# A change to a kernel

A Trainium2 kernel in raw Bass. Each change is traced through the code before it is run; then its result is given, and at the end why.

## The inputs

From the reference program:

~~~python
D_MODEL = 1024
BATCH = 1
SEQ = 512
DEPTH = 1
DEC_BATCH = 8
DEC_SEQ = 4
PAST_LEN = 4096
PAGE_SIZE = 128
HEAD_DIM = 64
NSA_HEADS = 8
NSA_KV_GROUPS = 2
NSA_REP = NSA_HEADS // NSA_KV_GROUPS
NSA_N_BRANCH = 3
CMP_BLOCK = 32
CMP_STRIDE = 16
CMP_SPAN = CMP_BLOCK // CMP_STRIDE
CMP_HIDDEN = 128
SEL_BLOCK = 64
N_SEL = 16
NSA_WINDOW = 512
BLOCKS_PER_PAGE = PAGE_SIZE // SEL_BLOCK
DIL_CONFIGS = ((128, 1), (512, 4), (2048, 16))
N_DIL_GROUPS = 3
DIL_HEADS = 8
SGU_CHUNK = 128
SGU_GROUPS = 8
SGU_WIDTH = SGU_GROUPS * HEAD_DIM
D_FF = 4 * D_MODEL
N_BRANCHES = 3
NSA_Q_W = NSA_HEADS * HEAD_DIM
NSA_KV_W = NSA_KV_GROUPS * HEAD_DIM
DIL_W = DIL_HEADS * HEAD_DIM
COL_SPLITS = (NSA_Q_W, 2 * NSA_N_BRANCH * NSA_KV_W, NSA_N_BRANCH * NSA_HEADS, 3 * N_DIL_GROUPS * DIL_W, 2 * SGU_WIDTH, N_BRANCHES * D_MODEL)
D_IN = sum(COL_SPLITS)
SPLIT_POINTS = tuple(int(c) for c in np.cumsum(COL_SPLITS)[:-1])
BLOCK_Q = 128
SEL_Q_BLOCK = 32
FORCED_SCORE = 1e4
RMS_EPS = 1e-6
~~~

The reference program's inputs, by name, type and shape:

~~~text
x_prompt: float32 [1, 512, 1024]
x_sample: float32 [8, 4, 1024]
cache_cmp_kv: float32 [320, 1, 128, 2, 2, 64]
cache_sel_kv: float32 [320, 1, 128, 2, 2, 64]
cache_win_kv: float32 [8, 1, 512, 2, 2, 64]
cache_dil1_kv: float32 [8, 1, 128, 2, 8, 64]
cache_dil2_kv: float32 [8, 1, 512, 2, 8, 64]
cache_dil3_kv: float32 [8, 1, 2048, 2, 8, 64]
page_table: int32 [8, 32]
norm_mix_g: float32 [1, 1024]
w_in: float32 [1, 1024, 10008]
cmp_pe: float32 [1, 2, 32, 64]
cmp_w1: float32 [1, 2, 2048, 128]
cmp_b1: float32 [1, 2, 128]
cmp_w2: float32 [1, 2, 128, 64]
sgu_ln_g: float32 [1, 512]
sgu_ln_b: float32 [1, 512]
sgu_w: float32 [1, 8, 128, 128]
sgu_b: float32 [1, 8, 128]
w_branch_a: float32 [1, 512, 1024]
w_branch_b: float32 [1, 512, 1024]
w_branch_c: float32 [1, 512, 1024]
w_out: float32 [1, 1024, 1024]
norm_mlp_g: float32 [1, 1024]
w_up: float32 [1, 1024, 4096]
w_down: float32 [1, 4096, 1024]
norm_final_g: float32 [1024]
~~~

## The kernel

This version passes the check below. Parts that the changes do not touch are left out, as marked.

~~~python
from contextlib import ExitStack
import numpy as np
import concourse.bass as bass
from concourse import mybir
F32 = mybir.dt.float32
I32 = mybir.dt.int32
ALU = mybir.AluOpType
ACT = mybir.ActivationFunctionType
AX = mybir.AxisListType
P = 128
D = 1024
KD = D // P
SEQ = 512
B = 8
S = 4
NS = B * S
# ... lines 17 to 29 left out
JJ = 8
HID = 128
# ... lines 32 to 42 left out
UNIT = KD * P
# ... lines 44 to 49 left out
C_MC = C_HEAD
C_M4 = C_MC + 512
C_M16 = C_M4 + 512
# ... lines 53 to 56 left out
C_END = C_TRI + P
# ... lines 58 to 67 left out
def shape_constants():
# ... lines 69 to 73 left out
    for at, d in ((C_MC, 1), (C_M4, 4), (C_M16, 16)):
# ... lines 75 to 123 left out
def weight_stream(w_in, w_a, w_b, w_c, w_out, w_up, w_down):
    w = np.zeros((N_UNITS, P, UNIT), np.float32)
# ... lines 126 to 139 left out
    for i in range(4):
        w[U_V + i] = v[:, 2 * i:2 * i + 2].reshape(P, UNIT)
# ... lines 142 to 147 left out
    for f in range(12):
# ... lines 149 to 152 left out
        w[U_BR + f] = np.concatenate([cols(br[f % 3], c) for c in two], 1).reshape(P, UNIT)
    for j in range(8):
        w[U_OUT + j] = cols(w_out, P * j + np.arange(P))[:, [0, 2, 4, 6, 1, 3, 5, 7]].reshape(P, UNIT)
    for j in range(32):
        unit(U_UP + j, w_up, P * j + np.arange(P))
    for j in range(8):
        m = cols(w_down, P * j + np.arange(P))
        for q in range(4):
            k = 8 * q + np.array([0, 2, 4, 6, 1, 3, 5, 7])
            w[U_DN + 8 * (j // 2) + 2 * q + j % 2] = m[:, k].reshape(P, UNIT)
    return w
def sample_caches(cmp, sel, win, dil):
    n = len(cmp)
    out = {
        "cmp_pages": cmp.reshape(n, 4, 2, JJ, 2, 2, G, DH).transpose(0, 5, 4, 7, 2, 6, 3, 1
# ... lines 168 to 183 left out
class Chain:
    def __init__(self, eng, sem):
        self.eng, self.sem, self.n, self.base, self.per = eng, sem, 0, 0, 0
    def on(self, eng):
        self.eng = eng
# ... lines 189 to 196 left out
    def wait(self):
        at = self.base + self.n
        hold(self.eng, self.sem, at)
# ... lines 200 to 207 left out
def hold(eng, sem, value):
    if not isinstance(value, int):
        eng.wait_ge(*MET)
    eng.wait_ge(sem, value)
def trunk(nc, t):
    ctx = ExitStack()
    with ctx:
        def sb(name, shape, stack=ctx, dt=F32):
            return stack.enter_context(nc.sbuf_tensor(name, shape, dt))
        def sem(name):
            return ctx.enter_context(nc.semaphore(name))
        banks = [ctx.enter_context(nc.psum_tensor(f"bank{i}", [P, 512], F32)) for i in range(8)]
        con = sb("con", [P, C_END])
# ... lines 221 to 228 left out
        qkS = sb("qkS", [P, 4, 9, NS])
        bgate = sb("bgate", [P, 2, 3])
        ident = con[:, C_ID:C_ID + P]
        ones = con[:, C_ONE:C_ONE + P]
# ... lines 233 to 246 left out
        def bulk_copies(eng, n):
            for name, b in bulk[sent["n"]:sent["n"] + n]:
# ... lines 249 to 251 left out
                if sent["n"] and sent["n"] % 2 == 0:
                    eng.wait_ge(sm["bulk_done"], 16 * sent["n"])
                m = {"dil3": 73, "dil2": 16, "dil1": 4, "win": 4}[name]
                eng.dma_start(
# ... lines 256 to 266 left out
        def unit_landed(eng, u, turn=0, per=0):
            hold(eng, w_landed[u % RING], turn * (per // RING * 16) + 16 * (u // RING + 1))
# ... lines 269 to 274 left out
        w1 = sb("w1", [P, 2, 16, HID], pc)
# ... lines 276 to 287 left out
        wr = sb("wring", [P, RING, UNIT], pR)
# ... lines 289 to 321 left out
        s_gexp = sem("gate_tanh")
        s_gate = sem("gate_ready")
        s_uo = sem("u_ready")
        s_vz = sem("v_bank_ready")
        s_vz_read = sem("v_rows_scaled")
        s_gel0 = sem("v_rows_squared")
        s_xg = sem("input_weighted")
        s_rr = sem("deviations_turned")
        s_gel1 = sem("gelu_square")
        s_gel2 = sem("gelu_inner")
        s_gel3 = sem("gelu_tanh")
        s_ln = sem("ln_centred")
        s_lnv = sem("ln_squares_summed")
        s_std = sem("ln_deviation")
        s_v_ready = sem("v_ready")
        s_ws = sem("spatial_weights_ready")
        s_mix = sem("mixed_ready")
        s_rows = sem("gate_rows_landed")
        s_scr = sem("scratch_written")
        s_sgl = sem("sgu_landed")
        s_cw = sem("cmp_weights_landed")
        s_stat = sem("rows_written")
        def squares_pe(pe, k):
            pe.wait_ge(sm["sq_ready"], k + 1)
            for hf in range(2):
                last = pe.matmul(banks[hf][:, 0:HT], ones, sq(k)[:, HT * hf:HT * hf + HT],
                                 start=(k == 0), stop=(k == KD - 1))
            if k == KD - 1:
                last.then_inc(sm["ss_ready"], 1)
        ROWS = (NI,) + tuple(range(NI))
        def rows_of(i):
            return P if i < NI else NS
        def v_bank(i):
            return banks[4 + i] if i < NI else banks[3]
        def v_product(pe, i, k):
            m = rows_of(i)
            return pe.matmul(v_bank(i)[0:m, :], xT[:, k, i * P:i * P + m],
                             ring_slot(wr, U_V + k // 2)[:, (k % 2) * 512:(k % 2) * 512 + 512],
                             start=(k == 0), stop=(k == KD - 1))
        def t_tile(pe, wr, u, n, turn=0, per=0, m=P):
            unit_landed(pe, u, turn, per)
            w = ring_slot(wr, u)
            for k in range(KD):
                pe.matmul(banks[n % 2][0:m, 0:HT], w[:, k * P:k * P + m], hT[:, k, 0:HT],
                          start=(k == 0), stop=(k == KD - 1))
            for k in range(KD):
                last = pe.matmul(banks[2 + n % 2][0:m, 0:HT], w[:, k * P:k * P + m],
                                 hT[:, k, HT:NT], start=(k == 0), stop=(k == KD - 1))
            return last
        def mix_bank(n):
            return banks[(1, 4, 5, 0)[n]]
        CHUNKS = 4 * B
        CHUNKS_FIRST = 4
        NBLOCKS = 32
        cx_even = (wr[:, 2:4, :].rearrange("p u n -> p (u n)"), row[:, 0:2 * UNIT])
# ... lines 377 to 382 stand in the diff
            eng.wait_ge(s_xl[c % 2 if c // 2 % 2 == 0 else 2], 256 * (c // 4 + 1))
        def page_of(page, v):
            return t["cmp_pages"][bass.ds(page, 1), v, :, :].rearrange("o p n -> (o p) n")
        def load_even(sp, q, v):
            for i in range(16):
                if i % 8 == 0:
                    pages = page_numbers(mybir.EngineType.SP, q // 2 * PAGES + 16 * (q % 2) + i, 8)
                sp.dma_start(cx_even[v][:, P * i:P * i + P], page_of(pages[i % 8], v)
                             ).then_inc(s_xl[v], 16)
        def load_odd(sp, q):
            for i in range(16):
                if i % 8 == 0:
                    pages = page_numbers(mybir.EngineType.SP, q // 2 * PAGES + 16 * (q % 2) + i, 8)
                sp.dma_start(cx_odd[:, :, P * i:P * i + P],
                             t["cmp_pages"][bass.ds(pages[i % 8], 1), :, :, :].rearrange(
                                 "o v p n -> p (o v) n")).then_inc(s_xl[2], 16)
        with nc.Block() as block:
            @block.sync
            def _(sp):
                sp.dma_start(con[:, 0:C_HEAD], t["con"][:, 0:C_HEAD]).then_inc(sm["const_landed"], 16)
                sp.dma_start(norm_g[:, :, :], t["norm_g"]).then_inc(sm["const_landed"], 16)
                for k in range(KD):
                    sp.dma_start(xT[:, k, :], t["xT"][:, k, :]).then_inc(x_landed[k], 16)
                    if k in (0, 3):
                        load_units(sp, wr, k // 3, 1)
                load_units(sp, wr, 2, RING - 2)
                sp.dma_start(con[:, C_HEAD:C_M4], t["con"][:, C_HEAD:C_M4]).then_inc(s_sgl, 16)
                sp.dma_start(con[:, C_M1:], t["con"][:, C_M1:]).then_inc(s_sgl, 16)
                sp.dma_start(row[:, R_SGU:], t["row"][:, R_SGU:]).then_inc(s_sgl, 16)
                sp.dma_start(ln_gb[:, 0, :], t["ln_g"].to_broadcast([P, 512])
                             ).then_inc(s_sgl, 16)
                sp.dma_start(ln_gb[:, 1, :], t["ln_b"].to_broadcast([P, 512])
                             ).then_inc(s_sgl, 16)
                sp.dma_start(wsT[:, :, :], t["wsT"]).then_inc(s_sgl, 16)
                sp.dma_start(ws4[:, :, :], t["ws4"]).then_inc(s_sgl, 16)
                for hh in range(2):
                    sp.dma_start(bs[hh * DH:hh * DH + DH, :, :],
                                 t["bs"][hh:hh + 1].to_broadcast([DH, 4, P + NS])).then_inc(s_sgl, 16)
                sp.dma_start(pt[:, :], t["page_table"]).then_inc(s_sgl, 16)
                load_units(sp, wr, RING, U_DIL - RING)
                sp.dma_start(w1[:, :, :, :], t["w1"]).then_inc(s_cw, 16)
                sp.dma_start(w2[:, :, :], t["w2"]).then_inc(s_cw, 16)
                sp.dma_start(pe_t[:, :, :], t["pe_t"]).then_inc(s_cw, 16)
                sp.dma_start(b1[:, :], t["b1"]).then_inc(s_cw, 16)
                sp.wait_ge(s_ws, 1)
                sp.wait_ge(sm["w_used"], 16)
                load_even(sp, 0, 0)
                sp.wait_ge(s_t_read, 14)
                sp.wait_ge(s_t_readS, 10)
                sp.dma_start(t["kvT"], kvT[:, :, :]).then_inc(sm["out_done"], 16)
                sp.dma_start(t["kvS"], kvS[:, :, :]).then_inc(sm["out_done"], 16)
                load_even(sp, 0, 1)
                sp.wait_ge(s_v_ready, NI + 1)
                sp.dma_start(t["sgu_v"], vn[0:NS, NI, :]).then_inc(sm["out_done"], 16)
                sp.wait_ge(s_tr_read, 4)
                for g in range(G):
                    sp.dma_start(t["scr_gate"][:, g].rearrange("b s r c -> b s (r c)"),
                                 gate_s[:, 12 * g:12 * g + 12]).then_inc(s_scr, 16)
                sp.dma_start(t["scr_v"], newn[:, 0:2, :]).then_inc(s_scr, 16)
            @block.gpsimd
# ... lines 443 to 448 stand in the diff
                for k in range(KD):
                    act.wait_ge(x_landed[k], 16)
                    act.activation(sq(k), xT[:, k, :], ACT.Square).then_inc(sm["sq_ready"], 1)
                act.wait_ge(sm["const_landed"], 32)
                act.wait_ge(sm["ss_ready"], 1)
                for hf in range(2):
                    last = act.activation(rstd[:, HT * hf:HT * hf + HT], banks[hf][:, 0:HT], ACT.Sqrt,
                                          scale=1.0 / D, bias=con[:, C_EPS:C_EPS + 1])
                last.then_inc(sm["std_ready"], 1)
                def a_half(n):
                    act.wait_ge(sm["w_used"], n + 5)
                    dst = qaT[:, n, :] if n < 4 else kvT[:, n - 8, :]
                    act.activation(dst[:, 0:HT], banks[n % 2][:, 0:HT], ACT.Copy).then_inc(s_t_read, 1)
                for i, at in enumerate(ROWS):
                    m = rows_of(at)
                    act.wait_ge(s_vz_read, i + 1)
                    if i:
                        act.wait_ge(s_lnv, i)
                    act.activation(tmp[0:m, 0:512], vn[0:m, at, :], ACT.Square).then_inc(s_gel0, 1)
                    act.wait_ge(s_gel2, i + 1)
                    act.activation(tmp2[0:m, 0:512], tmp2[0:m, 0:512], ACT.Tanh,
                                   scale=GELU_C).then_inc(s_gel3, 1)
                    act.wait_ge(s_ln, i + 1)
                    act.activation(tmp[0:m, 0:512], vn[0:m, at, :], ACT.Square,
                                   accum_out=var[0:m, at:at + 1]).then_inc(s_lnv, 1)
                    if i >= 2:
                        a_half(i - 2)
                a_half(3)
                for n in range(4):
                    act.wait_ge(sm["w_used"], 9 + n)
                    if n:
                        act.wait_ge(s_uo, n)
                    else:
                        act.wait_ge(s_lnv, NI + 1)
                    bP, bS = banks[n % 2], banks[2 + n % 2]
                    act.activation(uT[:, n, 0:HT], bP[:, 0:HT], ACT.Copy)
                    act.activation(uT[:, n, HT:NT], bS[:, 0:HT], ACT.Copy)
                    act.activation(tmp[:, 0:HT], bP[:, 0:HT], ACT.Square)
                    act.activation(tmp[:, HT:NT], bS[:, 0:HT], ACT.Square).then_inc(s_t_read, 1)
                    act.wait_ge(s_gel2, 6 + n)
                    act.activation(tmp2[:, :], tmp2[:, :], ACT.Tanh, scale=GELU_C).then_inc(s_gel3, 1)
                act.activation(var[:, :], var[:, :], ACT.Sqrt, scale=1.0 / 512,
                               bias=con[:, C_EPS + 1:C_EPS + 2]).then_inc(s_std, 1)
                for n in range(8, 14):
                    a_half(n)
                act.wait_ge(sm["w_used"], 19)
                act.activation(gate_t[:, 0:HT], banks[0][0:24, 0:HT], ACT.Tanh, scale=0.5)
                act.activation(gate_t[:, HT:NT], banks[2][0:24, 0:HT], ACT.Tanh,
                               scale=0.5).then_inc(s_t_read, 1)
            @block.vector
            def _(dve):
                ch = dve_chain.on(dve)
                dve.wait_ge(sm["const_landed"], 32)
                ch.count(dve.memset(var[:, :], 1.0))
                for k in range(KD):
# ... lines 504 to 532 left out
                for i, at in enumerate(ROWS):
# ... lines 534 to 550 left out
                    dve.tensor_scalar(v, v, mean[0:m, 0:1], None, ALU.subtract).then_inc(s_ln, 1)
# ... lines 552 to 572 left out
                for h in range(8):
                    dve.tensor_tensor(wsT[:, h, :], wsT[:, h, :], con[:, C_TRI:C_TRI + P], ALU.mult)
# ... lines 575 to 658 left out
                        last = pe.transpose(banks[6 + j][:, i * P:i * P + P],
                                            kvT[:, kv, i * P:i * P + P], ident)
                last.then_inc(s_tr_ready, 1)
                pe.wait_ge(s_ws, 1)
                pe.wait_ge(s_v_ready, NI + 1)
                for n in range(4):
                    if n == 3:
                        pe.wait_ge(s_t_read, 15)
                        pe.wait_ge(s_tr_read, 2)
                        for j, kv in enumerate((3, 5, 4, 5)):
                            pe.transpose(banks[6][0:NS, j * P:j * P + P], kvS[:, kv, :], ident)
                        pe.wait_ge(s_gate, 1)
                        for i in range(NI + 1):
                            m = rows_of(i)
                            last = pe.transpose(banks[7][0:m, i * 24:i * 24 + 24],
                                                gate_t[:, i * P:i * P + m], ident[0:24, 0:24])
                        last.then_inc(s_tr_ready, 1)
                    for c in range(NI + 1):
                        m = rows_of(c)
                        for hh in range(2):
                            h = 2 * n + hh
                            r = slice(hh * DH, hh * DH + DH)
                            dst = mix_bank(n)[r, c * P:c * P + P] if c < NI \
                                else banks[3][r, n * NS:n * NS + NS]
                            w = wsT[:, h, :] if c < NI else ws4[:, h, :]
                            last = pe.matmul(dst, vn[0:m, c, h * DH:h * DH + DH], w, start=True,
                                             stop=True)
                    last.then_inc(s_mix, 1)
        p1.close()
        s_bias = sem("cmp_bias_ready")
        s_cx = sem("cmp_rows_ready")
        s_hid = sem("cmp_hidden_summed")
        s_c1 = sem("cmp_first_half")
        s_c2 = sem("cmp_joined")
        s_c3 = sem("cmp_square")
        s_c4 = sem("cmp_inner")
        s_c5 = sem("cmp_tanh")
        s_c6 = sem("cmp_gelu")
        s_ck = sem("cmp_kv_summed")
        s_ckr = sem("cmp_kv_ready")
        s_sc = sem("scores_ready")
        s_sread = sem("scores_read")
        s_mx = sem("maxima_ready")
        s_exp = sem("exp_ready")
        s_prob = sem("probs_ready")
        s_tp = sem("group_ready")
        s_ptc = sem("group_copied")
        p2 = ExitStack()
        SEGP = SEQ // 16
        cxp = sb("cxp", [P, 2, JJ, 2 * SEGP + 2], p2)
        hidp = sb("hidp", [HID, 2, G, SEGP], p2)
        sqp = sb("sqp", [HID, 2, G, SEGP], p2)
        kcP = sb("kcP", [P, NC_P], p2)
        vcP = sb("vcP", [NC_P, P], p2)
        hid = sb("hid", [HID, 2, 2, G, NSEG + 2], p2)
# ... lines 714 to 722 stand in the diff
        s_hi = sem("cmp_hidden_inner")
        s_ht = sem("cmp_hidden_tanh")
        s_ho = sem("cmp_hidden_ready")
        def hidden_pe(pe, kv):
            if kv:
                pe.wait_ge(s_c2, 1)
            for hf in range(2):
                for jj in range(JJ):
                    last = pe.matmul(banks[4 + hf][:, 0:2 * SEGP + 2], w1[:, kv, 8 * hf + jj, :],
                                     cxp[:, kv, jj, :], start=(jj == 0), stop=(jj == JJ - 1))
            last.then_inc(s_hid, 1)
        def second_pe(pe):
            pe.wait_ge(s_c6, 2)
            for g in range(G):
                pe.matmul(banks[4][g * DH:g * DH + DH, 0:NC_P], w2[:, 0, :], hidp[:, 0, g, 0:NC_P],
                          start=True, stop=True)
            for g in range(G):
                last = pe.matmul(banks[5][0:NC_P, g * DH:g * DH + DH], hidp[:, 1, g, 0:NC_P],
                                 w2[:, 1, :], start=True, stop=True)
            last.then_inc(s_ck, 1)
        def bias_dve(dve, ch, kv):
            dve.wait_ge(s_hid, kv + 1)
            x = bias[:, kv:kv + 1]
            ch.link(dve.tensor_tensor(x, banks[4][:, 2 * SEGP:2 * SEGP + 1], b1[:, kv:kv + 1],
                                      ALU.add))
            dve.tensor_tensor(x, x, banks[5][:, 2 * SEGP + 1:2 * SEGP + 2],
                              ALU.add).then_inc(s_bias, 1)
        def hidden_act(act, kv):
            act.wait_ge(s_bias, kv + 1)
            act.activation(hidp[:, kv, :, :],
                           banks[4][:, 0:2 * SEGP].rearrange("p (g s) -> p g s", g=G),
                           ACT.Identity, bias=bias[:, kv:kv + 1]).then_inc(s_c1, 1)
            act.wait_ge(s_c2, kv + 1)
            act.activation(sqp[:, kv, :, 0:NC_P], hidp[:, kv, :, 0:NC_P], ACT.Square).then_inc(s_c3, 1)
        def tanh_act(act, kv):
            act.wait_ge(s_c4, kv + 1)
            x = sqp[:, kv, :, 0:NC_P]
            act.activation(x, x, ACT.Tanh, scale=GELU_C * GELU_A).then_inc(s_c5, 1)
        def join_dve(dve, kv):
            dve.wait_ge(s_c1, kv + 1)
            h = hidp[:, kv, :, 0:NC_P]
            dve.tensor_tensor(h, h, banks[5][:, 0:2 * SEGP].rearrange(
                "p (g s) -> p g s", g=G)[:, :, 1:SEGP], ALU.add).then_inc(s_c2, 1)
        def inner_dve(dve, kv):
            h, q = hidp[:, kv, :, 0:NC_P], sqp[:, kv, :, 0:NC_P]
            dve.wait_ge(s_c3, kv + 1)
            dve.scalar_tensor_tensor(out=q, in0=q, scalar=1.0 / GELU_A, in1=h, op0=ALU.add,
                                     op1=ALU.mult).then_inc(s_c4, 1)
        def outer_dve(dve, kv):
            h, q = hidp[:, kv, :, 0:NC_P], sqp[:, kv, :, 0:NC_P]
            dve.wait_ge(s_c5, kv + 1)
            dve.scalar_tensor_tensor(out=h, in0=q, scalar=1.0, in1=h, op0=ALU.add,
                                     op1=ALU.mult).then_inc(s_c6, 1)
        PAIRS = [(r, i) for i in range(NI - 1, -1, -1) for r in range(R)]
        def pair(n):
            r, i = PAIRS[n]
            return r, i, P * (i + 1)
        FIRST_GROUP2 = [0]
        for n in range(len(PAIRS)):
            FIRST_GROUP2 += [FIRST_GROUP2[-1] + PAIRS[n][1] + 3 + (n % 2 == 1)]
        GROUPS2 = FIRST_GROUP2[-1]
        def projects(n, last):
            return n % 2 == 1 and (n == len(PAIRS) - 1) == last
        def group2_at(n, kind, k=0):
            if kind == "project":
                return FIRST_GROUP2[n + 1] - 1 if projects(n, True) else FIRST_GROUP2[n]
            return FIRST_GROUP2[n] + projects(n, False) + {"flip": k, "sum": PAIRS[n][1] + 2}[kind]
        def group2_free_pe(pe, n):
            if n >= 2:
                pe.wait_ge(s_ptc, n - 1)
        def tiles2(n):
            return att[:, 2560 * (n % 2):2560 * (n % 2) + 2560].rearrange("p (h c) -> p h c", h=2)
        flat_b = obT[:, :, :].rearrange("p t q -> p (t q)")
        flipped = [flat_b[:, 0:1024], flat_b[:, 1024:2048]]
        flipped_c = [att[:, 5120:5248], att[:, 5248:5376]]
        class Parts:
            def __init__(self):
                self.n, self.left = 0, 3 * CHUNKS_FIRST
            def step(self):
                self.left = min(6, 3 * CHUNKS - self.n)
            def take(self, n=None):
                n = self.left if n is None else min(n, self.left)
# ... lines 805 to 823 stand in the diff
                kv = c % 2
                if part == 0:
                    chunk_landed(pe, c)
# ... lines 827 to 835 stand in the diff
                    w, rows = ((w1[:, kv, jj, :], x[:, :, 1, :, jj, :]),
                               (w1[:, kv, JJ + jj, :], x[:, :, 0, :, jj, :]),
                               (w_diff[kv][:, P * jj:P * jj + P], d[:, :, :, jj, :]))[part]
                    last = pe.matmul(
                        banks[6 + c % 2][:, P * part:P * part + P].rearrange(
                            "p (g a m) -> p g a m", g=G, m=4),
                        w, rows.rearrange("p a g m -> p g a m"), start=(jj == 0), stop=(jj == JJ - 1))
                if part == 2:
                    last.then_inc(s_x, 1)
        def chunk_blocks(c, shift):
            b, h, kv = c // 4, c // 2 % 2, c % 2
            at = 1 + P * h - shift
            return hid[:, b % 2, kv, :, at:at + P].rearrange("p g (m e) -> p g m e", e=2)
        def chunk_product(c, part):
            return banks[6 + c % 2][:, P * part:P * part + P].rearrange("p (g m) -> p g m", g=G)
        def both(x):
            return x.unsqueeze(3).to_broadcast([P, G, 64, 2])
        def parts_act(act, parts):
            for n in parts:
                c = n // 3
                if n % 3 < 2:
                    continue
                b = c // 4
                act.wait_ge(s_x, c + 1)
                if c % 4 == 0 and b >= 2:
                    act.wait_ge(s_tp, group2_at(2 * b - 3, "project") + 1)
                act.activation(chunk_blocks(c, 0), both(chunk_product(c, 0)), ACT.Identity,
                               bias=bias[:, c % 2:c % 2 + 1]).then_inc(s_xe, 1)
        def parts_dve(dve, ch, parts):
            for n in parts:
                c = n // 3
                if n % 3 < 2:
                    continue
                dve.wait_ge(s_xe, c + 1)
                even = chunk_blocks(c, 0)[:, :, :, 0]
# ... lines 871 to 876 stand in the diff
            if b or kv:
                act.wait_ge(s_ho, 2 * b + kv)
            act.activation(hsq[:, :, 0:NC_S], hid[:, b % 2, kv, :, 1:1 + NC_S],
                           ACT.Square).then_inc(s_hs, 1)
        def inner_unit_dve(dve, n, kv):
            b = n // 2
            q = hsq[:, :, 0:NC_S]
            dve.wait_ge(s_hs, 2 * b + kv + 1)
            dve.scalar_tensor_tensor(out=q, in0=q, scalar=1.0 / GELU_A,
                                     in1=hid[:, b % 2, kv, :, 1:1 + NC_S],
                                     op0=ALU.add, op1=ALU.mult).then_inc(s_hi, 1)
        def tanh_unit_act(act, n, kv):
            b = n // 2
            act.wait_ge(s_hi, 2 * b + kv + 1)
            act.activation(hsq[:, :, 0:NC_S], hsq[:, :, 0:NC_S], ACT.Tanh,
                           scale=GELU_C * GELU_A).then_inc(s_ht, 1)
        def outer_unit_dve(dve, n, kv):
            b = n // 2
            h = hid[:, b % 2, kv, :, 1:1 + NC_S]
            dve.wait_ge(s_ht, 2 * b + kv + 1)
            dve.scalar_tensor_tensor(out=h, in0=hsq[:, :, 0:NC_S], scalar=1.0, in1=h, op0=ALU.add,
                                     op1=ALU.mult).then_inc(s_ho, 1)
        def project_pe(pe, n):
            b, at = n // 2, group2_at(n, "project")
            bank = banks[4 + at % 2]
            pe.wait_ge(s_ho, 2 * b + 2)
            group2_free_pe(pe, at)
            h = hid[:, b % 2]
            for g in range(G):
                pe.matmul(bank[g * DH:g * DH + DH, 0:NC_S], w2[:, 0, :], h[:, 0, g, 1:1 + NC_S],
                          start=True, stop=True)
            for c, m in enumerate((P, NC_S - P)):
                for g in range(G):
                    to = 256 + c * P + g * DH
                    last = pe.matmul(bank[0:m, to:to + DH], h[:, 1, g, 1 + c * P:1 + c * P + m],
                                     w2[:, 1, :], start=True, stop=True)
            last.then_inc(s_tp, 1)
        def project_act(act, n):
            b, at = n // 2, group2_at(n, "project")
            bank = banks[4 + at % 2]
            act.wait_ge(s_tp, at + 1)
            act.activation(kc[:, b, 0:NC_S], bank[:, 0:NC_S], ACT.Copy, scale=0.5)
            act.activation(vc[:, b, 0, :], bank[:, 256:256 + P], ACT.Copy, scale=0.5)
            act.activation(vc[0:P - 1, b, 1, :], bank[0:P - 1, 256 + P:512], ACT.Copy,
                           scale=0.5).then_inc(s_ptc, 1)
        def scores2_ab_pe(pe, n):
            r, i, w = pair(n)
            if n:
                pe.wait_ge(s_sread, 2 * n)
            for m, kv in ((0, 2), (2, 4)):
                for hh in range(2):
                    p = slice(hh * DH, hh * DH + DH)
                    last = pe.matmul(banks[m + hh][:, 0:w], qaT[p, r, i * P:i * P + P], kvT[p, kv, 0:w],
                                     start=True, stop=True)
            last.then_inc(s_sc, 1)
# ... lines 932 to 999 left out
        def mask2_ab_dve(dve, ch, n):
            r, i, w = pair(n)
            T = tiles2(n)
            causal = con[:, C_MC + 384 - P * i:C_MC + 512]
# ... lines 1004 to 1010 left out
        def max2_dve(dve, ch, n):
# ... lines 1012 to 1018 left out
            mask = con[:, C_CMP + 32 * i:C_CMP + 32 * i + NC_P]
# ... lines 1020 to 1026 left out
            ch.wait()
            ch.link(dve.tensor_reduce(m[:, :, 0], T[:, :, 2 * w:2 * w + NC_P], AX.X, ALU.max))
            dve.tensor_scalar(att_m[:, n % 2, :], att_m[:, n % 2, :], -SCALE, None,
                              ALU.mult).then_inc(s_mx, 2)
        def exp2_act(act, n):
            r, i, w = pair(n)
            T = tiles2(n)
            act.wait_ge(s_mx, 2 * n + 2)
            for hh in range(2):
                for k, (at, c) in enumerate(((2 * w, NC_P), (0, w), (w, w))):
                    x = T[:, hh, at:at + c]
                    last = act.activation(x, x, ACT.Exp, scale=SCALE,
                                          bias=att_m[:, n % 2, 3 * hh + k:3 * hh + k + 1],
                                          accum_out=att_d[:, n % 2, 3 * hh + k:3 * hh + k + 1])
                last.then_inc(s_exp, 1)
        def norm2_dve(dve, ch, n):
            r, i, w = pair(n)
            T, d = tiles2(n), att_d[:, n % 2, :]
            d3 = d.rearrange("p (h k) -> p h k", h=2)
            dve.wait_ge(s_exp, 2 * n + 2)
            valid = con[:, C_CMV + 32 * i:C_CMV + 32 * i + NC_P]
            ch.count(dve.tensor_tensor(T[:, 0, 2 * w:2 * w + NC_P], T[:, 0, 2 * w:2 * w + NC_P], valid,
                                       ALU.mult))
            ch.link(dve.tensor_tensor(T[:, 1, 2 * w:2 * w + NC_P], T[:, 1, 2 * w:2 * w + NC_P], valid,
                                      ALU.mult))
            ch.link(dve.tensor_reduce(d3[:, :, 0], T[:, :, 2 * w:2 * w + NC_P], AX.X, ALU.add))
            ch.link(dve.tensor_scalar(d3[:, :, 0], d3[:, :, 0], 1e-30, None, ALU.max))
            ch.link(dve.reciprocal(d, d))
            gates = gate_n[:, i, :].rearrange("p (h r k) -> p h r k", h=2, r=R)[:, :, r, :]
            ch.link(dve.tensor_tensor(d3, d3, gates, ALU.mult))
            for hh in range(2):
                if hh:
                    for g in range(2):
                        x = T[:, g, 2 * w:2 * w + NC_P]
                        ch.count(dve.tensor_scalar(x, x, d[:, 3 * g:3 * g + 1], None, ALU.mult))
                for k in range(2):
                    x = T[:, hh, w * k:w * k + w]
                    ins = dve.tensor_scalar(x, x, d[:, 3 * hh + 1 + k:3 * hh + 2 + k], None, ALU.mult)
                    if k == 0:
                        ch.count(ins)
                    else:
                        ins.then_inc(s_prob, 1)
        with nc.Block() as block:
            @block.sync
            def _(sp):
                for q in range(1, CHUNKS // 2):
                    if q % 2:
                        if q >= 3:
                            sp.wait_ge(s_x, 2 * q - 2)
                        load_odd(sp, q)
                    else:
                        for v in range(2):
                            sp.wait_ge(s_x, 2 * q - 3 + v)
                            load_even(sp, q, v)
                sp.wait_ge(s_x, CHUNKS)
# ... lines 1082 to 1093 stand in the diff
                for i in range(2):
# ... lines 1095 to 1102 stand in the diff
            def _(act):
                fill = Parts()
                for kv in range(2):
                    hidden_act(act, kv)
                for kv in range(2):
                    tanh_act(act, kv)
                parts_act(act, fill.take(6))
                act.wait_ge(s_ck, 1)
                act.activation(kcP[:, :], banks[4][:, 0:NC_P], ACT.Copy, scale=0.5)
                act.activation(vcP[:, :], banks[5][0:NC_P, 0:P], ACT.Copy, scale=0.5).then_inc(s_ckr, 1)
                parts_act(act, fill.take(3))
                exp2_act(act, 0)
                parts_act(act, fill.take())
                for n in range(len(PAIRS)):
                    r, i, w = pair(n)
                    fill.step()
                    if n % 2 == 0:
                        square_act(act, n, 0)
                    parts_act(act, fill.take(1 if i == 3 else 2))
                    if projects(n, False):
                        project_act(act, n)
                    for k in range(i + 1):
                        flip2_act(act, n, k)
                        parts_act(act, fill.take(1))
                    flip2_c_act(act, n)
                    parts_act(act, fill.take(1))
                    if n % 2 == 0:
                        tanh_unit_act(act, n, 0)
                    if n + 1 < len(PAIRS):
                        exp2_act(act, n + 1)
                    if n % 2 == 0:
                        square_act(act, n, 1)
                    values2_act(act, n)
                    if n % 2 == 0:
                        tanh_unit_act(act, n, 1)
                    parts_act(act, fill.take())
                    if projects(n, True):
                        project_act(act, n)
            @block.vector
            def _(dve):
                ch = dve_chain.on(dve)
                fill = Parts()
                dve.wait_ge(s_cw, 64)
                ch.count(dve.memset(hid[:, :, :, :, 0:1], 0))
                for kv in range(2):
                    for g in range(G):
                        for j2 in range(2):
                            src = kvT[g * DH:g * DH + DH, kv, :].rearrange(
                                "p (a s j t) -> p t a j s", a=SEQ // P, s=8, t=2)[:, j2]
                            dst = cxp[j2 * DH:j2 * DH + DH, kv, :, SEGP * g:SEGP * g + SEGP]
                            ch.count(dve.tensor_copy(dst.rearrange("p j (a s) -> p a j s", s=8), src))
                    dve.tensor_copy(cxp[:, kv, :, 2 * SEGP:2 * SEGP + 2],
                                    pe_t[:, kv, :].rearrange("p (f j) -> p j f", f=2)).then_inc(s_cx, 1)
                mask2_ab_dve(dve, ch, 0)
                for kv in range(2):
# ... lines 1158 to 1168 left out
                for n in range(len(PAIRS)):
# ... lines 1170 to 1187 left out
                    elif n < 8:
                        out, x, y = (("T1", "T3", "B11"), ("T2", "B22", "T1"), ("T3", "B22", "T3"),
                                     ("T4", "B21", "T2"))[n // 2]
                        ch.link(dve.tensor_tensor(HH[out], HH[x], HH[y], ALU.subtract))
                    parts_dve(dve, ch, fill.take())
            @block.tensor
            def _(pe):
                fill = Parts()
                scores2_ab_pe(pe, 0)
                pe.wait_ge(s_cw, 64)
# ... lines 1198 to 1232 left out
        w1f = w1[:, :, :, :].rearrange("p k j h -> p (k j h)")
# ... lines 1234 to 1237 left out
        u2, u3 = con[:, C_MC:C_MC + HT], con[:, C_CMP:C_CMP + HT]
# ... lines 1239 to 1322 left out
        def weights_dve(dve, p, n):
# ... lines 1324 to 1326 left out
            if n == 0:
# ... lines 1328 to 1330 left out
                dve.tensor_tensor(a21, a11, a21, ALU.subtract).then_inc(s_pw, 1)
            elif n == 1:
                dve.wait_ge(s_pw, 4 * p + 1)
                dve.tensor_tensor(sum2, sum1, a11, ALU.subtract).then_inc(s_pw, 1)
            else:
                dve.wait_ge(s_pw, 4 * p + 3)
                dve.tensor_tensor(a12, a12, sum2, ALU.subtract).then_inc(s_pw, 1)
# ... lines 1338 to 1387 left out
        def projected(eng, t, units):
            eng.wait_ge(s_ps, 7 * (5 * t + (3 if units == 6 else 5)))
# ... lines 1390 to 1475 left out
        def mask3_dve(dve, ch, b, groups):
            t, i, w, wc, first, nt = step_of(b)
            for g in groups:
                at, bank, n = ((2 * w, 0, wc), (0, 0, w), (w, 2, w))[g]
                m = (con[:, C_M1 + (P if i == 0 else 0):C_M1 + 256],
                     con[:, C_M4 + 384 - P * i:C_M4 + 512], con[:, C_M16 + 384 - P * i:C_M16 + 512])[g]
# ... lines 1482 to 1509 left out
        with nc.Block() as block:
            @block.sync
            def _(sp):
# ... lines 1513 to 1529 left out
                sp.dma_start(con[:, C_M4:C_M1], t["con"][:, C_M4:C_M1]).then_inc(s_m4, 16)
# ... lines 1531 to 1577 left out
            def _(dve):
# ... lines 1579 to 1594 left out
                for b in range(STEPS):
# ... lines 1596 to 1601 left out
                    if b % 4 == 0:
                        p = b // 4
                        projected(dve, p, 9)
                        ch.count(dve.tensor_copy(qkS[:, p, :, :], dq2[:, p % 2, :, SEQ:NT]))
# ... lines 1606 to 1621 left out
                ch.count(dve.tensor_tensor(HH["T3"], HH["B22"], HH["T3"], ALU.subtract))
# ... lines 1623 to 1694 left out
        dvn = con[0:3 * S, C_HEAD:C_HEAD + GB * 512].rearrange("p (j n) -> p j n", j=GB)
        gw = [xk[:, UNIT * i:UNIT * i + UNIT] for i in range(2)]
# ... lines 1697 to 1734 left out
        def quad_landed(eng, n):
            for who in range(2):
                got = sum(quad_shares(m)[who] for m in range(n % NQ, n + 1, NQ))
                if quad_shares(n)[who]:
                    eng.wait_ge(s_ql[n % NQ][who], 16 * got)
        def quad_read(eng, n):
            name, gg, c = QUADS[n]
            if name == "win_k":
                eng.wait_ge(s_w, gg + 1)
            elif name == "sel":
                eng.wait_ge(s_s, 8 * gg + c + 1)
            elif name == "sel_v":
                eng.wait_ge(s_e, 10 * gg + c + 1)
            elif name == "win_v":
                eng.wait_ge(s_e, 10 * gg + 9)
            elif name == "dil_k":
                eng.wait_ge(s_ds, 9 * gg + c + 1)
            else:
                eng.wait_ge(s_dvv, 10 * gg + c + 1)
        def load_quad(eng, engine, who, n):
# ... lines 1755 to 1757 left out
            if n >= NQ:
                quad_read(eng, n - NQ)
            slot = ring[:, n % NQ, :, :]
            done = s_ql[n % NQ][who]
            if name in ("sel", "sel_v"):
                kv = int(name == "sel_v")
                for j in (2 * who, 2 * who + 1):
                    pages = page_numbers(engine, (GB * gg + j) * PAGES + 4 * c, 4)
                    for i, page in enumerate(pages):
                        eng.dma_start(
# ... lines 1768 to 1782 left out
            eng.dma_start(slot, src).then_inc(done, 16)
# ... lines 1784 to 1815 left out
        def select_dve(dve, ch, gg):
# ... lines 1817 to 1836 left out
            ch.link(dve.tensor_scalar(sc[:, :], sc[:, :], TAKEN, 1.0, ALU.is_equal, ALU.subtract))
            ch.link(dve.tensor_scalar(sc[:, :], sc[:, :], -NEG, None, ALU.mult))
        def window_pe(pe, gg):
# ... lines 1840 to 1850 left out
            for g in range(3):
                for k in range(4):
                    for j in range(GB):
                        new = slice(S * (GB * gg + j), S * (GB * gg + j) + S)
                        pe.matmul(banks[3][NS * j:NS * j + NS, S * g:S * g + S],
                                  lq[gg][:, j, g, 32 * k:32 * k + 32], qkS[:, k, 3 + g, new],
# ... lines 1857 to 2111 left out
        with nc.Block() as block:
# ... lines 2113 to 2171 left out
            def _(dve):
# ... lines 2173 to 2181 left out
                for gg in range(2):
                    ch.link(dve.memset(lq[gg][:, :, :, :], 0.0))
                    for g in range(3):
                        for hh in range(2):
                            rows = slice(hh * DH, hh * DH + DH)
                            last = dve.tensor_copy(
                                lq[gg][rows, :, g, :].rearrange(
                                    "p j (k c) -> p j k c", c=34)[:, :, :, hh:hh + 25:8],
                                qkS[rows, :, g, 16 * gg:16 * gg + 16].rearrange(
# ... lines 2191 to 2252 left out
        wr7 = sb("wring7", [P, 6, UNIT], p6)
# ... lines 2254 to 2276 left out
        def stream_landed(eng, x):
            s = x % 6
            eng.wait_ge(w_landed[s], 16 * (-(-(U_MIX + GP - s) // RING) + x // 6 + 1))
# ... lines 2280 to 2301 left out
        def input_sum(dve, b, n):
            out, x, y = {"T1": ("T1", "T3", "B11"), "T2": ("T2", "B22", "T1"),
                         "T3": ("T3", "B22", "T3"), "T4": ("T4", "B21", "T2")}[n]
            return dve.tensor_tensor(b[out], b[x], b[y], ALU.subtract)
        def weight_sum(dve, w, n):
            out, x, y, op = (("S1", "S3", "A22", ALU.add), ("S2", "S1", "A11", ALU.subtract),
                             ("S3", "A11", "S3", ALU.subtract), ("S4", "A12", "S2", ALU.subtract))[n]
# ... lines 2309 to 2314 left out
        def made6(eng, at, n):
            if n == 3:
                eng.wait_ge(s_bu, at + 1)
            else:
                eng.wait_ge(s_bm, 6 * at + ORDER.index(n) + 1)
# ... lines 2320 to 2537 left out
        homes += [con[:, C_MC:C_MC + QT], con[:, C_MC + QT:C_MC + 2 * QT],
                  row[:, 0:QT], row[:, QT:2 * QT],
                  qkS[:, :, :, :].rearrange("p a b q -> p (a b q)")[:, 0:QT]]
# ... lines 2541 to 2556 left out
        def pair_landed(eng, v):
            for x in range(U7 + 2 * v, U7 + 2 * v + 2):
                stream_landed(eng, x)
# ... lines 2560 to 2574 left out
        with nc.Block() as block:
# ... lines 2576 to 2589 left out
            def _(act):
                def root(n, hf, bank):
                    act.wait_ge(sm["ss_ready"], 2 * n + hf)
                    act.activation(rstd[:, HT * hf:HT * hf + HT], bank[:, 0:HT], ACT.Sqrt,
                                   scale=1.0 / D, bias=con[:, C_EPS:C_EPS + 1]
# ... lines 2595 to 2805 left out
_IN = [("xT", (P, KD, NT)), ("con", (P, C_END)), ("row", (P, R_END)), ("norm_g", (P, 3, KD)),
       ("w", (N_UNITS, P, UNIT)), ("ln_g", (1, 512)), ("ln_b", (1, 512)), ("wsT", (P, 8, P)),
       ("ws4", (NS, 8, NS)), ("bs", (2, 4, P + NS)),
       ("w1", (P, 2, 16, HID)), ("w2", (HID, 2, DH)), ("pe_t", (P, 2, 16)), ("b1", (HID, 2)),
# ... lines 2810 to 2815 left out
def kernel(x_prompt, x_sample, cache_cmp_kv, cache_sel_kv, cache_win_kv, cache_dil1_kv,
# ... lines 2817 to 2823 left out
    con, row = shape_constants()
    a = {
        "xT": x.reshape(NT, KD, P).transpose(2, 1, 0),
        "con": con, "row": row,
# ... lines 2828 to 2836 left out
        "w1": f(cmp_w1)[0].reshape(2, 16, P, HID).transpose(2, 0, 1, 3),
# ... lines 2838 to 2866 left out
    kv = o["kvT"].transpose(2, 1, 0).reshape(1, 1, SEQ, 3, 2, G, DH)
# ... lines 2868 to 2879 left out
~~~

## The check

Each version is built for the chip and then run in the instruction-level simulator with its race detector on. The run must end, and the outputs must be finite and agree with the reference within bounds. A version can fail by a data race, a semaphore race, a deadlock, NaN or inf, wrong values, a read of memory that it has not written, or a refusal by the build. The simulator fills memory that was never written with NaN and refuses most reads of bytes that still belong to an earlier tile.

## Change 1, to the kernel above

~~~diff
--- before.py
+++ after.py
@@ -377,6 +377,8 @@
         cx_odd = wr[:, :, :].rearrange("p (h u) n -> p h (u n)", h=3)[:, 0::2, :]
         s_xl = [sem("even_keys_landed"), sem("even_values_landed"), sem("odd_pages_landed")]
         s_x = sem("chunk_summed")
+        w_diff = (qkS[:, :, :, :].rearrange("p a b q -> p (a b q)")[:, 0:UNIT], con[:, C_M4:C_M4 + UNIT])
+        s_wd = sem("weights_subtracted")
         def chunk_home(c):
             return cx_even[c % 2] if c // 2 % 2 == 0 else cx_odd[:, c % 2, :]
         def chunk_landed(eng, c):
@@ -443,6 +445,11 @@
             def _(pool):
                 pool.wait_ge(s_sgl, 16 * 10)
                 bulk_copies(pool, 4)
+                pool.wait_ge(s_cw, 64)
+                for kv in range(2):
+                    pool.tensor_tensor(w_diff[kv].rearrange("p (j h) -> p j h", j=JJ),
+                                       w1[:, kv, 0:JJ, :], w1[:, kv, JJ:2 * JJ, :],
+                                       ALU.subtract).then_inc(s_wd, 1)
             @block.scalar
             def _(act):
                 ch = Chain(act, sm["act_chain"])
@@ -714,9 +721,8 @@
         hsq = att[:, 5376:5376 + G * NSEG].rearrange("p (g s) -> p g s", g=G)
         cx_diff = (sb("cx_diff", [P, UNIT], p2)[:, :],
                    cxp[:, :, :, :].rearrange("p v j n -> p (v j n)")[:, 0:UNIT])
-        w_diff = (qkS[:, :, :, :].rearrange("p a b q -> p (a b q)")[:, 0:UNIT], con[:, C_M4:C_M4 + UNIT])
-        s_wd = sem("weights_subtracted")
         s_xd = sem("segments_subtracted")
+        s_xd2 = sem("first_segments_subtracted")
         s_xe = sem("chunk_first_half_read")
         s_xa = sem("chunk_joined")
         s_hs = sem("cmp_hidden_squared")
@@ -805,19 +811,15 @@
                 self.left -= n
                 self.n += n
                 return range(self.n - n, self.n)
-        def diff_pool(pool, c):
-            chunk_landed(pool, c)
+        def diff(eng, c):
+            chunk_landed(eng, c)
             if c >= 2:
-                pool.wait_ge(s_x, c - 1)
+                eng.wait_ge(s_x, c - 1)
             elif c == 1:
-                pool.wait_ge(s_hid, 2)
+                eng.wait_ge(s_hid, 2)
             x = chunk_home(c).rearrange("p (a e n) -> p a e n", a=16, e=2)
-            pool.tensor_tensor(cx_diff[c % 2].rearrange("p (a n) -> p a n", a=16),
-                               x[:, :, 0, :], x[:, :, 1, :], ALU.subtract).then_inc(s_xd, 1)
-        def weights_pool(pool, kv):
-            pool.tensor_tensor(w_diff[kv].rearrange("p (j h) -> p j h", j=JJ),
-                               w1[:, kv, 0:JJ, :], w1[:, kv, JJ:2 * JJ, :],
-                               ALU.subtract).then_inc(s_wd, 1)
+            eng.tensor_tensor(cx_diff[c % 2].rearrange("p (a n) -> p a n", a=16),
+                              x[:, :, 0, :], x[:, :, 1, :], ALU.subtract).then_inc(s_xd if c >= 2 else s_xd2, 1)
         def parts_pe(pe, parts):
             for n in parts:
                 c, part = n // 3, n % 3
@@ -827,9 +829,9 @@
                     if c >= 2:
                         pe.wait_ge(s_xa, c - 1)
                 if part == 2:
-                    if c < 2:
-                        pe.wait_ge(s_wd, kv + 1)
-                    pe.wait_ge(s_xd, c + 1)
+                    if c == 0:
+                        pe.wait_ge(s_wd, 2)
+                    hold(pe, *((s_xd, c - 1) if c >= 2 else (s_xd2, c + 1)))
                 x = chunk_home(c).rearrange("p (a e g j m) -> p a e g j m", a=16, e=2, g=G, j=JJ)
                 d = cx_diff[c % 2].rearrange("p (a g j m) -> p a g j m", a=16, g=G, j=JJ)
                 for jj in range(JJ):
@@ -871,6 +873,8 @@
                 ch.link(dve.tensor_tensor(even, even, chunk_product(c, 2), ALU.add))
                 x = chunk_blocks(c, 1)
                 dve.tensor_tensor(x, x, both(chunk_product(c, 1)), ALU.add).then_inc(s_xa, 1)
+                if c + 2 < CHUNKS:
+                    diff(dve, c + 2)
         def square_act(act, n, kv):
             b = n // 2
             act.wait_ge(s_xa, 4 * b + 4)
@@ -1082,12 +1086,8 @@
                 load_units(sp, wr, U_DIL, RING)
             @block.gpsimd
             def _(pool):
-                pool.wait_ge(s_cw, 64)
-                for kv in range(2):
-                    weights_pool(pool, kv)
-                    diff_pool(pool, kv)
-                for c in range(2, 4):
-                    diff_pool(pool, c)
+                for c in range(2):
+                    diff(pool, c)
                 pool.wait_ge(s_scr, 48)
                 pool.dma_start(bgate[:, :, :], t["scr_gate"].rearrange(
                     "(t j) g s r c -> (j g s r) t c", t=2)).then_inc(s_rows, 16)
@@ -1095,8 +1095,6 @@
                     for b in range(B):
                         pool.dma_start(t["new_win"][b, 512 - S:512, P * i:P * i + P],
                                        newn[S * b:S * b + S, 2 + i, :]).then_inc(sm["store_done"], 16)
-                for c in range(4, CHUNKS):
-                    diff_pool(pool, c)
                 pool.wait_ge(s_rows, 16)
                 pool.wait_ge(sm["store_done"], 16 * 2 * B)
             @block.scalar
~~~

### Trace

**1. The hunks in order.**
- Hunk 1: `w_diff` (flat `qkS[0:UNIT]` and `con[:, C_M4:C_M4 + UNIT]`) and `s_wd` are defined before block 1.
- Hunk 2: Pool in block 1 gains `wait_ge(s_cw, 64)` and two `tensor_tensor` subtracts from `w1` into `w_diff`, each incrementing `s_wd`.
- Hunk 3: the old definitions go, and one new semaphore `s_xd2` appears.
- Hunk 4: `diff_pool` becomes `diff(eng, c)`, incrementing `s_xd2` for c < 2 and `s_xd` for c >= 2. `weights_pool` is removed.
- Hunk 5: PE part 2 waits `s_wd` 2 at c == 0, and `s_xd2` c + 1 or `s_xd` c - 1.
- Hunk 6: `parts_dve` ends chunk c with `diff(dve, c + 2)` when c + 2 < 32.
- Hunks 7 and 8: Pool in block 2 keeps only `diff` for c = 0, 1. Its `s_cw` wait and the chunks 2 to 31 go.

**2. Sources of the early weight subtraction.** Does Pool read `w1` before it lands? SP issues `w1`, `w2`, `pe_t`, `b1` in block 1, each with 16 on `s_cw`, total 64. Only the full 64 satisfies the wait, so all four are complete. `w1` is allocated near line 269, before block 1. Pool operands are SBUF float32, with 8 x 128 = 1024 elements on each side, and Pool touches no PSUM. This closes at `pool.wait_ge(s_cw, 64)`.

**3. Destinations of the early subtraction.** `qkS` is 4 * 9 * 32 = 1152 words per partition, so 1024 fit. Its printed writes for real contents come in the dilated block (`ch.count(dve.tensor_copy(qkS[:, p, :, :], ...`), after the chunk work. For `con`, SP in block 1 loads `C_HEAD:C_M4` and `C_M1:`, skipping `C_M4:C_M1`, so the masks there have no contents until the later `con[:, C_M4:C_M1]` load on `s_m4`. `C_M4 + 1024` equals `C_M16 + 512`; the line fixing `C_M1` is left out. Could a block 1 load overlap the write? Pool first waits `s_sgl` for 160. The increments count con 2, row 1, ln 2, wsT 1, ws4 1, bs 2, pt 1 = 10, times 16 = 160. Any such load is therefore complete. The printed block 1 readers of `con` use the EPS, ID, ONE and TRI columns. Some block 1 lines of DVE and PE are left out and cannot be tested.

**4. Can block 1 hang on the new wait?** Pool waits for SP's four transfers. SP waits there on ring use and later on `s_ws`, `s_t_read`, `s_t_readS`, `s_v_ready`, `s_tr_read`, none raised by a printed Pool line. The bulk copies stand before the new wait, so they are not delayed by it. PE later needs `s_wd >= 2`, which requires both Pool instructions to complete. The single wait at c == 0 also covers chunk 1, because `parts_pe` goes through parts in increasing n.

**5. Counts of the split semaphores.** Chunk 0: Pool raises `s_xd2` to 1 and PE waits 1. Chunk 1: 2 and 2. Chunk 2: DVE raises `s_xd` to 1 and PE waits 2 - 1 = 1. Chunk 17: value 16, wait 16. Chunk 31: value 30, wait 30. DVE at c = 29 makes chunk 31; c = 30 and 31 make none. Each semaphore has one incrementing engine, so no wait can be met by a mixture of engines. `hold` with a Python int is just `wait_ge`.

**6. Reuse of `cx_diff`.** Does DVE overwrite a buffer PE still reads? Chunk 2 writes `cx_diff[0]`, last read by chunk 0 part 2. `diff` waits `s_x >= c - 1 = 1`, which PE increments on that last matmul. Chunk 3 writes the `cxp` alias after `s_x >= 2`. Chunk 31 waits `s_x >= 30`, meaning chunk 29 is finished. Pool's writes for chunks 0 and 1 are ordered before DVE's through `s_xd2`, PE and `s_x`. Chunk 1's Pool write over `cxp` still waits `s_hid` 2, after both hidden products.

**7. Reads of the chunk pages.** Chunk 2 reads `cx_odd[:, 0]` after `s_xl[2] >= 256`; 16 DMAs of 16 make 256. Can the next load overwrite pages DVE is reading? The load for q = 3 (chunks 6, 7) waits `s_x >= 4`. Chunk 3's sum needed `s_xd >= 2`, so diffs 2 and 3 are complete. For q = 4, v = 0 (chunk 8 over chunk 4) the wait is `s_x >= 5`, and chunk 4's sum needed `s_xd >= 3`, its diff. For q = 15 the wait is 28, meaning chunks 26 and 27 are finished. The same chain keeps the next generation's increments on `s_xl` out of the current wait. After the loop `sp.wait_ge(s_x, CHUNKS)` protects diff 31 before `wr` is refilled.

**8. Is there a cycle now that DVE blocks on page loads?** After chunk c, DVE waits for chunk c + 2's landing and `s_x >= c + 1`. It had already waited `s_xe >= c + 1`, and ACT raises that after `s_x >= c + 1`, so the second wait is already met. First trip: chunk 2's load at q = 1 has no `s_x` wait. Chunk 4 (c = 2) needs `s_x >= 1`. Chunk 6 (c = 4) needs `s_x >= 4`, below the 5 already reached. Chunk 30 (c = 28) needs 28, and 29 is reached. SP is in order, with earlier loads needing less, and its loop waits on nothing but `s_x`. On the other side, PE part 0 of chunk c + 2 already waits `s_xa >= c + 1`, raised immediately before the diff on DVE. The new dependence adds no engine work between them. No cycle.

**9. Neighbours on DVE.** The instruction ahead of the diff writes `hid` and reads PSUM; the diff reads page buffers and writes `cx_diff`. No bytes are shared, so the Trainium skill's warning in "VectorE: DVE Perf Modes" that the DRAIN after every DVE op does not make a same-engine read-after-write safe does not bite. The same page warns about two SBUF inputs starting in different quadrants; both inputs here start at partition 0. The PE reader gets a completion increment attached to the instruction. `ch` counts are unaffected, since the diff does not use the chain.

**10. Removed Pool lines.** The `s_cw` wait went with the weights, and Pool's remaining diffs read no `w1`. Pool then waits `s_scr` 48, which SP raises in block 1 (two gates and `scr_v`: 3 x 16). The later Pool stores and waits stand. Nothing printed needs Pool's former program order with chunks 4 to 31.

**11. Build matters.** SBUF does not grow. One more semaphore is taken; the total is not fully printed, against the 256 on the core, of which some are reserved. `diff`'s closures (`cx_diff`, `s_xd`, `s_xd2`) exist before any call.

**12. Weighing.** No fault was found. The riskiest new access is DVE reading chunk c + 2's pages while SP refills that area; it closes through `s_xd` into `s_x` and the load's `sp.wait_ge(s_x, 2 * q - 2)`. What remains is an unprinted block 1 user of `qkS` or of the skipped `con` columns. The forecast is a pass.

Verdict before the run: it passes the check (chance of passing: 87 in 100).

### Result

The version passed the check. It also gave the right result on a Trainium2 chip.

## Why change 1 passed

A near version failed with a semaphore race:

~~~text
SemaphoreRace: DVE (I-4506) increments semaphore 175:segments_subtracted from 2 to 3 and is not ordered after PE (I-5446)'s wait for it >= 2, which can be met by Pool (I-3962) (incremented it to 2) and also by this update: on hardware the wait may pass after either.
~~~

From that version to this one:

~~~diff
--- before.py
+++ after.py
@@ -723,4 +723,5 @@
                    cxp[:, :, :, :].rearrange("p v j n -> p (v j n)")[:, 0:UNIT])
         s_xd = sem("segments_subtracted")
+        s_xd2 = sem("first_segments_subtracted")
         s_xe = sem("chunk_first_half_read")
         s_xa = sem("chunk_joined")
@@ -819,5 +820,5 @@
             x = chunk_home(c).rearrange("p (a e n) -> p a e n", a=16, e=2)
             eng.tensor_tensor(cx_diff[c % 2].rearrange("p (a n) -> p a n", a=16),
-                              x[:, :, 0, :], x[:, :, 1, :], ALU.subtract).then_inc(s_xd, 1)
+                              x[:, :, 0, :], x[:, :, 1, :], ALU.subtract).then_inc(s_xd if c >= 2 else s_xd2, 1)
         def parts_pe(pe, parts):
             for n in parts:
@@ -831,5 +832,5 @@
                     if c == 0:
                         pe.wait_ge(s_wd, 2)
-                    pe.wait_ge(s_xd, c + 1)
+                    hold(pe, *((s_xd, c - 1) if c >= 2 else (s_xd2, c + 1)))
                 x = chunk_home(c).rearrange("p (a e g j m) -> p a e g j m", a=16, e=2, g=G, j=JJ)
                 d = cx_diff[c % 2].rearrange("p (a g j m) -> p a g j m", a=16, g=G, j=JJ)
~~~

The easiest place to break was PE's wait before part 2 of chunk 1. Pool makes differences 0 and 1, and `parts_dve` makes the rest through `diff(dve, c + 2)`. For chunk 2, DVE's `diff` waits for its pages and for `s_x >= 1`, so it is ordered after chunk 0's product and not after PE's chunk 1 wait or Pool's second increment.

In the near version both engines incremented `s_xd`, and PE waited `pe.wait_ge(s_xd, c + 1)`. The message names this pair: DVE's step from 2 to 3 (its first increment, for chunk 2) is not ordered after PE's wait for 2, which Pool's increment to 2 also meets. If DVE finished before Pool's second subtract, the count 2 would release PE onto an unfinished `cx_diff[1]`.

The passing lines are `.then_inc(s_xd if c >= 2 else s_xd2, 1)` and `hold(pe, *((s_xd, c - 1) if c >= 2 else (s_xd2, c + 1)))`. Pool alone counts `s_xd2` to 2; DVE alone counts `s_xd` from 1 to 30. The deciding rule stands behind the message: an increment that a wait did not count but that could help meet it must be ordered after the wait or after the increments that the wait counted. The assignment of engines comes from the code.

The trace in hindsight. The forecast was right. Step 5 decided it: one incrementing engine for each semaphore, with waits 1 and 2 on `s_xd2` and `c - 1` on `s_xd`, up to 30 for chunk 31. Steps 6 to 8 close buffer reuse, page refill and the possible cycle with counts that recount correctly. Step 3 left block 1 users of `qkS` and the skipped `con` columns to left-out lines, and step 11 left the semaphore total open. The simulator pass settles both for the build and the race check, and the chip run gave the right result.

To carry over. When part of a sequence of increments moves to another engine, check whether the new engine's first increment is ordered after the consumer's wait for the old engine's last one, or after that last increment itself. If it is ordered after neither, give each engine its own semaphore and rebase the waits.
